# A change to a kernel

A Trainium2 kernel in Tile for eight cores. Each change is traced through the code before it is run; then its result is given, and at the end why.

## The inputs

From the reference program:

~~~python
D_MODEL = 1024
BATCH = 1
SEQ = 1024
DEPTH = 1
A_WIDTH = 256
A_GROUPS = 4
A_GDIM = A_WIDTH // A_GROUPS
CHUNK = 128
B_WIDTH = 256
POOL_WINDOWS = (2, 4, 8, 16)
B_GROUPS = len(POOL_WINDOWS)
B_GDIM = B_WIDTH // B_GROUPS
C_HEADS = 4
C_HEAD_DIM = 64
C_VDIM = 2 * C_HEAD_DIM
C_QK_WIDTH = C_HEADS * 2 * C_HEAD_DIM
C_V_WIDTH = C_HEADS * C_VDIM
Q_BLOCK = 128
N_BUCKETS = 32
MAX_EXACT = 16
MAX_DISTANCE = 128
IN_COLS = 2 * A_WIDTH + B_WIDTH + 2 * C_QK_WIDTH + C_V_WIDTH
N_BRANCH = 3
D_FF = 2816
CONV_WIDTH = 3
EPS = 1e-6
kernel_name = 'hybrid_gated_parallel_block'
_drawn_inputs = setup_float32
def setup_float32(seed: int = 0) -> dict:
    key = jax.random.key(0)
    ks = jax.random.split(key, 24)
    L, D = DEPTH, D_MODEL
    def nrm(k, shape, scale):
        return jax.random.normal(k, shape, jnp.float32) * scale
    def gain(k, shape):
        return 1.0 + nrm(k, shape, 0.05)
    return {
        'x': nrm(ks[0], (BATCH, SEQ, D), 1.0),
        'attn_norm_g': gain(ks[1], (L, D)),
        'w_in': nrm(ks[2], (L, D, IN_COLS), D ** -0.5),
        'w_gate': nrm(ks[3], (L, D, N_BRANCH * D), D ** -0.5),
        'b_gate': nrm(ks[4], (L, N_BRANCH * D), 0.01),
        'sgu_ln_g': gain(ks[5], (L, A_WIDTH)),
        'sgu_ln_b': nrm(ks[6], (L, A_WIDTH), 0.01),
        'sgu_w': nrm(ks[7], (L, A_GROUPS, CHUNK, CHUNK), CHUNK ** -0.5),
        'sgu_b': gain(ks[8], (L, A_GROUPS, CHUNK)),
        'proj_a': nrm(ks[9], (L, A_WIDTH, D), A_WIDTH ** -0.5),
        'pool_w': nrm(ks[10], (L, B_GROUPS, B_GDIM, B_GDIM), B_GDIM ** -0.5),
        'pool_scale': gain(ks[11], (L, B_WIDTH)),
        'proj_b': nrm(ks[12], (L, B_WIDTH, D), B_WIDTH ** -0.5),
        'diff_lam': nrm(ks[13], (L, 4, C_HEAD_DIM), 0.1),
        'diff_subln_g': gain(ks[14], (L, C_VDIM)),
        'proj_c': nrm(ks[15], (L, C_V_WIDTH, D), C_V_WIDTH ** -0.5),
        'w_out': nrm(ks[16], (L, D, D), D ** -0.5),
        'ffn_norm_g': gain(ks[17], (L, D)),
        'w_up': nrm(ks[18], (L, D, 2 * D_FF), D ** -0.5),
        'conv_w': nrm(ks[19], (L, CONV_WIDTH, D_FF), CONV_WIDTH ** -0.5),
        'conv_b': nrm(ks[20], (L, D_FF), 0.01),
        'w_down': nrm(ks[21], (L, D_FF, D), D_FF ** -0.5),
        'rel_bias': nrm(ks[22], (N_BUCKETS, C_HEADS), 0.5),
        'final_norm_g': gain(ks[23], (D,)),
    }
def setup_float32(seed=0):
    import zlib
    import numpy as np
    out = dict(_drawn_inputs(seed))
    spreads = {}
    factors = {'b_gate': 8.0,
     'sgu_ln_g': 4.987,
     'sgu_ln_b': 59.285,
     'sgu_b': 3.891,
     'pool_scale': 2.778,
     'diff_lam': 8.0,
     'diff_subln_g': 2.968,
     'conv_b': 24.651,
     'ffn_norm_g': 3.481}
    for name, (base, spread) in spreads.items():
        noise = np.random.default_rng([zlib.crc32(name.encode()), seed]).standard_normal(out[name].shape)
        drawn = base * np.exp(spread * noise) if base else spread * noise
        out[name] = jnp.asarray(drawn.astype(out[name].dtype))
    for name, factor in factors.items():
        out[name] = (out[name] * factor).astype(out[name].dtype)
    return out
def setup_inputs():
    return {k: jnp.asarray(v).astype(jnp.bfloat16) for k, v in setup_float32(0).items()}
~~~

## The kernel

This version passes the check below. Parts that the changes do not touch are left out, as marked.

~~~python
import math
import ml_dtypes
import numpy as np
import concourse.bass as bass
from concourse import mybir
from concourse.kernels.custom_comms.operand import DstId, remote_transfer
from concourse.libnrt import PhysicalAddress, logical_to_physical_core_id
from concourse.replica_groups import get_dma_mask_from_physical
BF = mybir.dt.bfloat16
F32 = mybir.dt.float32
ACT = mybir.ActivationFunctionType
ALU = mybir.AluOpType
AX = mybir.AxisListType
GROUP = [list(range(8))]
NBF = ml_dtypes.bfloat16
NEG = -1e30
def input_shard_spec():
    return {
        "rel_bias": (None, ("core_a", "core_b")),
        "w_down": (None, "hbm", None),
        "conv_w": (None, None, "hbm"),
        "conv_b": (None, "hbm"),
    }
def _bucket(r):
    n = max(r, 0)
    if n < 16:
        return n
    v = 16 + int(np.float32(np.log(np.float32(n) / np.float32(16))) / np.float32(math.log(8.0)) * np.float32(16))
    return min(v, 31)
def _consts():
    cb = np.zeros((128, 448), np.float32)
# ... lines 32 to 37 left out
    oh = np.zeros((2, 33, 512), np.float32)
    for j in range(2):
        for side in range(2):
            for b in range(2):
                delta = 0 if side == 0 else 64 * (2 * j - 1)
                for n in range(127):
                    r = 128 * (1 - b) + delta + 63 - n
                    col = (side * 2 + b) * 128 + n
                    if r < 0:
                        oh[j, 32, col] = 1.0
                    else:
                        oh[j, _bucket(r), col] += 1.0
                        oh[j, 31, col] -= 1.0
    pc = np.zeros((8, 128, 40), np.float32)
    wins = (2, 4, 8, 16)
    for c in range(8):
        for p in range(128):
            for blk in range(2):
                w = wins[2 * blk + p // 64]
                for t in range(16):
                    pc[c, p, blk * 16 + t] = w / min(t + 1, w) if c == 0 else 1.0
                pc[c, p, 37 + blk] = 1.0 / w
            pc[c, p, 32] = 0.0 if c == 0 else 1.0
            odd = c % 2 == 1
            pc[c, p, 33] = 1.0 if odd else 0.0
            pc[c, p, 34] = 1.0 if (not odd and c > 0) else 0.0
            pc[c, p, 35] = 1.0 if (odd and c > 1) else 0.0
            pc[c, p, 36] = 0.0 if odd else 1.0
            pc[c, p, 39] = 0.125
    return cb.astype(NBF), oh.astype(NBF), pc
def _peer(arm, r):
    return logical_to_physical_core_id(arm.logical - arm.logical % 8 + r, arm.node_id_4)
def _mask(arm, a, b):
    return get_dma_mask_from_physical(_peer(arm, a), _peer(arm, b))
def _bits(m):
    return bin(m).count("1")
def kernel(tc, ins, outs):
    nc = tc.nc
    out = outs[0]
    V, S, G, T = nc.vector, nc.scalar, nc.gpsimd, nc.tensor
    cb_np, oh_np, pc_np = _consts()
    cb_d = nc.inline_tensor(cb_np)
    oh_d = nc.inline_tensor(oh_np)
    pc_d = nc.inline_tensor(pc_np)
    pid = nc.partition_id()
    def send(cc, arm, r, dst_rank, src, dst):
        me = arm.logical % 8
        pa = PhysicalAddress.from_phys(_peer(arm, dst_rank))
        m = _mask(arm, me, dst_rank)
        return remote_transfer(dst_ids=[DstId(rid=pa.rid, pnc=pa.pnc)], dma_engine_mask=m, remote_sem=r.sem, src=src, dst=dst)
    def a2a(dst, src):
        with tc.collective(replica_groups=GROUP, shared_outs=[dst[:]], sems=1, alternate_barrier_sems=True) as cc:
            (r,) = cc.sems
            inc = cc.remote_dma_broadcast_einops(dst[:], src[:], remote_sem=r, rearrange="R p S f -> S p R f")
            cc.wait_inc(r, inc, acquire=[dst[:]])
    def pair(dst, src):
        with tc.collective(replica_groups=GROUP, shared_outs=[dst[:]], sems=1, alternate_barrier_sems=True) as cc:
            (r,) = cc.sems
            for arm in tc.SwitchCoreId([mybir.EngineType.Pool], n=128):
                me = arm.logical % 8
                cc.remote_dma_fused([send(cc, arm, r, me ^ 1, src[:], dst[:])])
                n = _bits(_mask(arm, me, me ^ 1))
            cc.wait_inc(r, n, acquire=[dst[:]])
    loads = []
    def after(i, *deps):
        for d in deps:
            tc.add_manual_dep(
                i.ins,
                d.ins.name,
                mybir.DependencyInfo(mybir.DependencyClass.Sync, mybir.DependencyReason.DATA),
                reason="load pacing",
            )
    def order(i, dep):
        tc.add_manual_dep(
            i.ins,
            dep.ins.name,
            mybir.DependencyInfo(mybir.DependencyClass.NoSync, mybir.DependencyReason.SCHED_ONLY),
            reason="queue order",
        )
    last_small = [None]
    def chained(dst, src, dep=None):
        i = nc.sync.dma_start(dst, src)
        if dep is not None:
            after(i, dep)
        if last_small[0] is not None:
            order(i, last_small[0])
        last_small[0] = i
    def load(dst, src, gate=2, dep=None):
        i = nc.sync.dma_start(dst, src)
        if dep is not None:
            after(i, dep)
        if len(loads) >= gate:
            after(i, loads[-gate])
        loads.append(i)
        return i
    with (
        tc.sbuf_pool(name="wt", bufs=1) as wt,
        tc.sbuf_pool(name="sb", bufs=1) as sb,
        tc.sbuf_pool(name="sb2", bufs=2) as sb2,
        tc.tile_pool(name="dr", bufs=1, space=bass.MemoryType.DRAM) as dr,
    ):
        x_sb = sb.tile([128, 1024], BF, name="x_sb")
        cb = sb.tile([128, 448], BF, name="cb")
        prA = sb.tile([8, 128], BF, name="prA")
        prB = sb.tile([72, 128], BF, name="prB")
        pc = sb.tile([128, 40], F32, name="pc")
        xs = sb.tile([128, 4, 1024], BF, name="xs")
        xv = ins["x"][0].rearrange("(m r j t) d -> r j t m d", r=2, j=2, t=64)
        for p in range(2):
            for r in range(2):
                nc.sync.dma_start(xs[64 * r : 64 * r + 64, 2 * p : 2 * p + 2, :], xv[r][bass.ds(pid % 2, 1), :, 2 * p : 2 * p + 2, :].rearrange("o t m d -> (o t) m d"))
        nc.sync.dma_start(x_sb[:], ins["x"][0, bass.ds(pid * 128, 128), :])
        nc.sync.dma_start(cb[:, 0:128], cb_d[:, 0:128])
        nc.scalar.dma_start(prA[:], ins["attn_norm_g"].rearrange("o (k p) -> (o k) p", p=128))
        ident = cb[:, 0:128]
        jmat = cb[0:64, 128:256]
        tri = cb[:, 256:384]
        e2 = cb[:, 384:448]
        mhalf = sb.tile([128, 8], F32, name="mhalf")
        warm = sb.tile([128, 1], F32, name="warm")
        ones = sb.tile([1, 128], BF, name="ones")
        V.memset(mhalf[:], -0.5)
        V.memset(warm[:], 1.0)
        V.memset(ones[:], 1.0)
        dummy = sb.tile([128, 512], BF, name="dummy")
        V.memset(dummy[:], 1.0)
        G.tensor_tensor(warm[:], warm[:], mhalf[:, 0:1], op=ALU.pow)
        warm2 = sb.tile([128, 1], F32, name="warm2")
        S.activation(warm2[:], mhalf[:, 0:1], ACT.Gelu)
        wabA = wt.tile([128, 8, 512], BF, name="wabA", tag="wab0")
        wabB = wt.tile([128, 8, 256], BF, name="wabB", tag="wab1")
        w_in = ins["w_in"][0].rearrange("(k p) n -> p k n", p=128)
        wqkv = wt.tile([128, 3, 8, 128], BF, name="wqkv")
        head = pid // 2
        def load_qkv(i, **kw):
            load(wqkv[:, i, :, :], w_in[:, :, bass.ds(head * 128 + (768 + 512 * i), 128)], **kw)
        sguw = sb.tile([128, 4, 128], BF, name="sguw")
        lng = sb.tile([128, 256], BF, name="lng")
        lnb = sb.tile([128, 256], BF, name="lnb")
        bs = sb.tile([1, 512], BF, name="bs")
        nc.gpsimd.dma_start(bs[:], ins["sgu_b"].rearrange("o g t -> o (g t)"))
        relb = sb.tile([33, 1], BF, name="relb")
        V.memset(relb[:], NEG)
        nc.gpsimd.dma_start(relb[0:32, :], ins["rel_bias"][:, :])
        oh = sb.tile([33, 512], BF, name="oh")
        nc.sync.dma_start(oh[:], oh_d[bass.ds(pid % 2, 1), :, :].rearrange("o p f -> (o p) f"))
        load_qkv(1)
        load_qkv(0)
        dl = sb.tile([128, 256], BF, name="dl")
        pwd = sb.tile([128, 2, 128], BF, name="pwd")
        V.memset(pwd[:], 0.0)
        pwv = ins["pool_w"][0].rearrange("(b g) c d -> g c b d", g=2)
        bgv = ins["b_gate"].rearrange("o (k p) -> (o k) p", p=128)
        rvd = dr.tile([1, 512], BF, name="rvd")
        rvs = sb.tile([1, 512], BF, name="rvs")
        hank = sb.tile([64, 4, 64], BF, name="hank")
        rvap = rvd[:]
        def load_mid(dep, dep1):
            for i in range(2):
                load(wabA[:, 4 * i : 4 * i + 4, :], w_in[:, 4 * i : 4 * i + 4, 0:512])
                order(loads[-1], loads[-2])
            load_qkv(2)
            order(loads[-1], loads[-2])
            order(nc.sync.dma_start(cb[:, 128:448], cb_d[:, 128:448]), loads[-1])
            order(nc.sync.dma_start(dl[:], ins["diff_lam"].rearrange("o a d -> o (a d)").partition_broadcast(128)), loads[-1])
            load(wabB[:], w_in[:, :, 512:768])
            order(loads[-1], loads[-2])
            last_small[0] = loads[-1]
        def load_small(dep):
            wgv = ins["w_gate"][0].rearrange("(k p) n -> p k n", p=128)
            load(wg[0][:], wgv[:, :, bass.ds(head * 256, 256)], dep=dep)
            order(loads[-1], last_small[0])
            last_small[0] = loads[-1]
            chained(sguw[:], ins["sgu_w"][0].rearrange("g t s -> t g s"))
            chained(lng[:], ins["sgu_ln_g"][0:1, :].partition_broadcast(128))
            chained(lnb[:], ins["sgu_ln_b"][0:1, :].partition_broadcast(128))
            for g in range(2):
                q = 64 * g
                chained(pwd[q : q + 64, :, q : q + 64], pwv[g])
            chained(pc[:], pc_d[bass.ds(pid, 1), :, :].rearrange("o p f -> (o p) f"))
        wg = [wt.tile([128, 8, 256], BF, name=f"wg{i}") for i in range(3)]
        pall = wt.tile([128, 8, 1024], BF, name="pall")
        pa, pb, pcw = pall[:, 0:2, :], pall[:, 2:4, :], pall[:, 4:8, :]
        wo = [wt.tile([128, 2, 1024], BF, name=f"wo{i}") for i in range(4)]
        fg = sb.tile([128, 1024], BF, name="fg")
        par = pid % 2
        fgroups = [(0, 2), (2, 2), (4, 2), (6, 2), (8, 3)]
        wup = [[None, None] for _ in fgroups]
# ... lines 226 to 228 left out
        def load_up(gi, half, dep=None):
            f0, nf = fgroups[gi]
            tag = {2: ("wg0", "wg1"), 3: ("wo0", "wo1"), 4: ("wab0", "wab1")}.get(gi, (f"wup{gi}_0", f"wup{gi}_1"))[half]
            w = wt.tile([128, 8, 128 * nf], BF, name=f"wup{gi}_{half}", tag=tag)
            load(w[:], wupv[:, :, bass.ds(par * 1408 + (2816 * half + 128 * f0), 128 * nf)], dep=dep)
            wup[gi][half] = w
        def load_down(gi, dep=None):
            f0, nf = fgroups[gi]
            wd = wt.tile([128, nf, 1024], BF, name=f"wdn{gi}", tag="wo2" if gi == 3 else f"wdn{gi}")
            load(wd[:], wdv[:, f0 : f0 + nf, :], dep=dep)
            wdn[gi] = wd
        def load_rest(dep, dep1):
            wgv = ins["w_gate"][0].rearrange("(k p) n -> p k n", p=128)
            for i in range(1, 3):
                load(wg[i][:], wgv[:, :, bass.ds(head * 256 + 1024 * i, 256)], dep=(None, dep1, None)[i])
                if i == 1:
                    order(loads[-1], last_small[0])
            load(pa, ins["proj_a"][0].rearrange("(k p) n -> p k n", p=128))
            load(pb, ins["proj_b"][0].rearrange("(k p) n -> p k n", p=128))
            pcv = ins["proj_c"][0].rearrange("(k p) n -> p k n", p=128)
            for i in range(2):
                load(pcw[:, 2 * i : 2 * i + 2, :], pcv[:, 2 * i : 2 * i + 2, :])
            wov = ins["w_out"][0].rearrange("(k p) n -> p k n", p=128)
            for i in range(4):
                load(wo[i][:], wov[:, 2 * i : 2 * i + 2, :])
            load_up(0, 0)
            load_up(0, 1)
        def rms(x_ap, rows, name, n_out, eps=1e-6):
            junk = sb.tile([128, 1024], BF, name="junk", tag="junk")
            ss = sb.tile([rows, 1], F32, name=f"ss_{name}")
            rr = sb.tile([rows, 1], F32, name=f"rr_{name}")
            S.activation(junk[0:rows, :], x_ap, ACT.Square, scale=1.0 / 32.0, accum_out=ss[:])
            G.tensor_scalar(ss[:], ss[:], eps, None, op0=ALU.add)
            G.tensor_tensor(rr[:], ss[:], mhalf[0:rows, 0:1], op=ALU.pow)
            return rr
        with (
            tc.sbuf_pool(name="ea", bufs=1) as ea,
            tc.psum_pool(name="psS", bufs=2) as psS,
            tc.psum_pool(name="psM", bufs=2) as psM,
            tc.psum_pool(name="psG", bufs=2) as psGt,
        ):
            def mt(shape, dt=F32):
                return psM.tile(shape, dt, name="m", tag="m")
            def gt(shape, dt=F32):
                return psGt.tile(shape, dt, name="g", tag="g")
            dps = gt([128, 512])
            for i in range(7):
                T.matmul(dps[:], lhsT=dummy[:, 0:128], rhs=dummy[:], start=True, stop=True)
            gps = mt([128, 8], BF)
            T.transpose(gps[:], prA[:], cb[0:8, 0:8])
            ag = sb.tile([128, 8], F32, name="ag")
            V.tensor_copy(ag[:], gps[:])
            dg = sb.tile([128, 5, 128], BF, name="dg")
            ss5 = sb.tile([128, 5], F32, name="ss5")
            r5 = sb.tile([128, 5], F32, name="r5")
            hraw = ea.tile([128, 8, 512], BF, name="hraw")
            hkt = ea.tile([128, 8, 512], BF, name="hkt")
            hT = sb.tile([128, 8, 128], BF, name="hT")
            def sqs(c, src, dep):
                junk = sb.tile([128, 1024], BF, name="junk", tag="junk")
                i = S.activation(junk[:], src, ACT.Square, scale=1.0 / 32.0, accum_out=ss5[:, c : c + 1])
                if dep is not None:
                    order(i, dep)
                return i
            def sqv(c, src, dep):
                junkv = sb.tile([128, 1024], BF, name="junkw", tag="junkw")
                i = V.scalar_tensor_tensor(junkv[:], src, 1.0 / 1024.0, src, op0=ALU.mult, op1=ALU.mult, accum_out=ss5[:, c : c + 1])
                order(i, dep)
                return i
            ls = sqs(0, xs[:, 0, :], None)
            lv = None
            for p in range(2):
                da = psS.tile([128, 4, 256], F32, name="sp", tag="sp")
                db = [(mt, gt)[p]([128, 2, 256]) for _ in range(2)]
                for k in range(8):
                    dst = da[:, k, :] if k < 4 else db[(k - 4) // 2][:, k % 2, :]
                    for m in range(2):
                        lt = T.matmul(dst[:, 128 * m : 128 * m + 128], lhsT=xs[:, 2 * p + m, 128 * k : 128 * k + 128], rhs=ident, start=True, stop=True)
                ts = slice(256 * p, 256 * p + 256)
                i = V.tensor_tensor(hraw[:, 0:4, ts], da[:], ag[:, 0:4].unsqueeze(2).broadcast_to([128, 4, 256]), op=ALU.mult)
                if lv is not None:
                    order(i, lv)
                lv = i
                for k in range(4, 8):
                    i = S.activation(hraw[:, k, ts], db[(k - 4) // 2][:, k % 2, :], ACT.Copy, scale=ag[:, k : k + 1])
                    order(i, ls)
                    ls = i
            cpa = ls
            lv = sqv(2, xs[:, 2, :], sqv(1, xs[:, 1, :], lv))
            ls = sqs(4, x_sb[:], sqs(3, xs[:, 3, :], ls))
            V.tensor_scalar(r5[:], ss5[:], 1e-6, None, op0=ALU.add)
            rpow = G.tensor_tensor(r5[:], r5[:], mhalf[:, 0:5], op=ALU.pow)
            for m in range(5):
                V.tensor_scalar(dg[:, m, :], ident, r5[:, m : m + 1], None, op0=ALU.mult)
            kp = mt([128, 512])
            qp = mt([128, 512])
            last = lt
            for dst, w in ((kp, 1), (qp, 0)):
                for k in range(8):
                    if w == 0 and k == 6:
                        rbp = gt([128, 512])
                        for m in range(4):
                            rbm = T.matmul(rbp[:, 128 * m : 128 * m + 128], lhsT=dummy[:, 0:128], rhs=dg[:, m, :], start=True, stop=True)
                            if m == 0:
                                order(rbm, last)
                        oa = psS.tile([128, 8, 128], F32, name="sp", tag="sp")
                        ob_ = gt([128, 3, 128])
                        for kk_ in range(8):
                            d_ = oa[:, kk_, :] if kk_ < 5 else ob_[:, kk_ - 5, :]
                            last = T.matmul(d_, lhsT=x_sb[:, 128 * kk_ : 128 * kk_ + 128], rhs=dg[:, 4, :], start=True, stop=True)
                            if kk_ == 0:
                                order(last, rbm)
                    qlast = T.matmul(dst[:], lhsT=wqkv[:, w, k, :], rhs=hraw[:, k, :], start=k == 0, stop=k == 7)
                    order(qlast, last)
                    last = qlast
            rb = sb.tile([128, 512], BF, name="rb")
            S.activation(rb[:], rbp[:], ACT.Copy)
            V.tensor_tensor(hT[:, 0:5, :], oa[:, 0:5, :], ag[:, 0:5].unsqueeze(2).broadcast_to([128, 5, 128]), op=ALU.mult)
            for k in range(5, 8):
                S.activation(hT[:, k, :], ob_[:, k - 5, :], ACT.Copy, scale=ag[:, k : k + 1])
            for br in range(3):
                order(S.dma_start(prB[8 + 2 * br : 10 + 2 * br, :], ins["b_gate"].rearrange("o (k p) -> (o k) p", p=128)[bass.ds(head * 2 + 8 * br, 2), :]), cpa)
            order(G.dma_start(prB[14:16, :], ins["pool_scale"].rearrange("o (k p) -> (o k) p", p=128)), rpow)
            order(G.dma_start(prB[0:8, :], ins["ffn_norm_g"].rearrange("o (k p) -> (o k) p", p=128)), rpow)
            order(G.dma_start(prB[16:17, :], ins["diff_subln_g"][:, :]), rpow)
            order(G.dma_start(prB[17:50, :], ins["conv_w"].rearrange("o w (f p) -> (o w f) p", p=128)), rpow)
            order(G.dma_start(prB[50:61, :], ins["conv_b"].rearrange("o (f p) -> (o f) p", p=128)), rpow)
            load_mid(None, None)
            def wabk(k, a, b):
                return wabA[:, k, a:b] if b <= 512 else wabB[:, k, a - 512 : b - 512]
            uvp = psS.tile([128, 2, 512], F32, name="sp", tag="sp")
            up = uvp[:, 0, 0:256].rearrange("p (b t) -> p b t", b=2)
            for b in range(2):
                for k in range(8):
                    order(T.matmul(up[:, b, :], lhsT=wabk(k, 128 * b, 128 * b + 128), rhs=hT[:, k, :], start=k == 0, stop=k == 7), qlast)
            uT = ea.tile([128, 2, 128], BF, name="uT")
            S.activation(uT[:], up, ACT.Gelu)
            vp = uvp[:, 1, 0:256]
            for k in range(8):
                last = T.matmul(vp, lhsT=hT[:, k, :], rhs=wabk(k, 256, 512), start=k == 0, stop=k == 7)
            rvp = gt([1, 512])
            rvm = T.matmul(rvp[:], lhsT=relb[:], rhs=oh[:], start=True, stop=True)
            S.activation(rvs[:], rvp[:], ACT.Copy)
            chained(rvd[:], rvs[:])
            chained(hank[:], bass.AP(tensor=rvap.tensor, offset=rvap.offset, ap=[[1, 64], [128, 4], [1, 64]]))
            vg = ea.tile([128, 256], F32, name="vg")
            gelu1 = S.activation(vg[:], vp, ACT.Gelu)
            zb = ea.tile([128, 2, 144], F32, name="zb")
            zl = ea.tile([128, 2, 16], F32, name="zl")
            zr = ea.tile([128, 2, 16], F32, name="zr")
            V.memset(zr[:], 0.0)
            kk = ea.tile([128, 512], BF, name="kk")
            kp2 = ea.tile([128, 512], BF, name="kp2")
            kv = ea.tile([128, 512], BF, name="kv")
            vp2 = ea.tile([128, 512], BF, name="vp2")
            kev = V.tensor_tensor(kk[:], kp[:], rb[:], op=ALU.mult)
            load_small(kev)
            qbd = ea.tile([128, 8, 128], BF, name="qbd")
            G.memset(qbd[0:64, :, 64:128], 0.0)
            G.memset(qbd[64:128, :, 0:64], 0.0)
            for h in range(2):
                hs = slice(64 * h, 64 * h + 64)
                qd = V.scalar_tensor_tensor(qbd[hs, :, hs], qp[hs, :].rearrange("p (b t) -> p b t", b=8), 0.125, rb[hs, :].rearrange("p (b t) -> p b t", b=8), op0=ALU.mult, op1=ALU.mult)
            hd = qd
            for q in range(4):
                hs = slice(2 * q, 2 * q + 2)
                hd0, hd = hd, V.tensor_tensor(hkt[:, hs, :], hraw[:, hs, :], rb[:].unsqueeze(1).broadcast_to([128, 2, 512]), op=ALU.mult)
                order(hd, hd0)
            vvp = gt([128, 4, 128])
            for m in range(4):
                for k in range(8):
                    vm = T.matmul(vvp[:, m, :], lhsT=hraw[:, k, 128 * m : 128 * m + 128], rhs=wqkv[:, 2, k, :], start=k == 0, stop=k == 7)
                    if m == k == 0:
                        order(vm, last)
            zp = mt([128, 2, 128])
            for b in range(2):
                for k in range(8):
                    T.matmul(zp[:, b, :], lhsT=wabk(k, 512 + 128 * b, 640 + 128 * b), rhs=hT[:, k, :], start=k == 0, stop=k == 7)
            S.activation(zb[:, :, 16:144], zp[:], ACT.Copy)
            V.tensor_copy(zl[:], zb[:, :, 128:144])
            vev = V.tensor_tensor(kv[:].rearrange("p (m d) -> p m d", m=4), vvp[:], r5[:, 0:4].unsqueeze(2).broadcast_to([128, 4, 128]), op=ALU.mult)
            order(vev, hd)
            with tc.collective(replica_groups=GROUP, shared_outs=[kp2[:], vp2[:], zr[:]], sems=2, alternate_barrier_sems=True) as cc:
                rk, rv = cc.sems
                for arm in tc.SwitchCoreId([mybir.EngineType.Pool], n=128):
# ... lines 414 to 416 left out
                    cc.wait_inc(rk, n, acquire=[kp2[:]])
                    cc.remote_dma_fused([send(cc, arm, rv, me ^ 1, kv[:], vp2[:])])
                    if me < 7:
                        cc.remote_dma_fused([send(cc, arm, rv, me + 1, zl[:], zr[:])])
                    if me > 0:
                        n += _bits(_mask(arm, me - 1, me))
                    cc.wait_inc(rv, n, acquire=[vp2[:], zr[:]])
            pps = gt([128, 61], BF)
            after(T.transpose(pps[:], prB[0:61, :], cb[0:61, 0:61]), qlast)
            pT = sb.tile([128, 61], F32, name="pT")
            V.tensor_copy(pT[:], pps[:])
            fgn, bgt, psc = pT[:, 0:8], pT[:, 8:14], pT[:, 14:16]
            cw, cbias = pT[:, 17:50], pT[:, 50:61]
            hbg = sb.tile([128, 6], F32, name="hbg")
            V.tensor_scalar(hbg[:], bgt, 0.5, None, op0=ALU.mult)
            sg = sb.tile([128, 1], F32, name="sg")
            V.tensor_scalar(sg[:], pT[:, 16:17], 0.8, None, op0=ALU.mult)
            load_rest(kev, vev)
            dlv = dl[:].rearrange("p (a b d) -> p a b d", a=2, b=2)
            lpr = sb.tile([128, 2, 64], F32, name="lpr")
            order(V.tensor_tensor(lpr[:], dlv[:, :, 0, :], dlv[:, :, 1, :], op=ALU.mult), kev)
            lsum = sb.tile([128, 2], F32, name="lsum")
            V.tensor_reduce(lsum[:], lpr[:], axis=AX.X, op=ALU.add)
            lexp = sb.tile([128, 2], F32, name="lexp")
            after(S.activation(lexp[:], lsum[:], ACT.Exp), gelu1)
            cvec = sb.tile([128, 1], F32, name="cvec")
            V.memset(cvec[:], 1.0)
            V.tensor_scalar(cvec[64:128, :], lexp[64:128, 1:2], lexp[64:128, 0:1], 0.2, op0=ALU.subtract, op1=ALU.subtract)
            ysend = ea.tile([128, 8, 64], BF, name="ysend")
            yc = ea.tile([128, 8, 64], BF, name="yc")
            ss8 = sb.tile([128, 4], F32, name="ss8")
            r8 = sb.tile([128, 4], F32, name="r8")
            ks, vs = (kk, kp2), (kv, vp2)
            gsab = ea.tile([128, 8, 256], BF, name="gsab", tag="hsend0")
            gsc = ea.tile([128, 8, 128], BF, name="gsc")
            tgab = ea.tile([128, 8, 256], BF, name="tgab", tag="hall0")
            tgcc = ea.tile([128, 8, 128], BF, name="tgcc")
            tgc = ea.tile([128, 3, 8, 128], BF, name="tgc")
# ... lines 455 to 457 left out
            def gates(i):
                br, b = divmod(i, 2)
                gp = gt([128, 512])
                for k in range(8):
                    gm = T.matmul(gp[:], lhsT=wg[br][:, k, 128 * b : 128 * b + 128], rhs=hkt[:, k, :], start=k == 0, stop=k == 7)
                    if i == 5:
                        if k == 5:
                            order(gm, last_av[0])
                        g5.append(gm)
                dst = gsab[:, :, 64 * i : 64 * i + 64] if br < 2 else gsc[:, :, 64 * b : 64 * b + 64]
                last_tanh[0] = S.activation(dst, gp[:].rearrange("p (s t) -> p s t", s=8), ACT.Tanh, bias=hbg[:, i : i + 1], scale=0.5)
            us_ = [None, None]
            yss = []
            def unpack(src, br, off, copy):
                for b in range(2):
                    o = tgc[:, br].rearrange("p (h b) (j t) -> p b h j t", b=2, j=2)[:, b]
                    u = us_[b] = copy(o, src[:, :, off + 64 * b : off + 64 * b + 64].rearrange("p (h j) t -> p h j t", j=2))
                return u
            acc = ea.tile([128, 8, 128], BF, name="acc")
            mg = ea.tile([128, 8, 128], BF, name="mg", tag="qbd")
            last_pr = [None]
            def project(pp, q, w, y, nk, dep=None):
                for b in range(4):
                    blk = 4 * q + b
                    for k in range(nk):
                        mm = T.matmul(pp[:, b, :], lhsT=w[:, k, 128 * blk : 128 * blk + 128], rhs=y(k), start=k == 0, stop=k == nk - 1)
                        if dep is not None and b == 0 and k == 0:
                            after(mm, dep)
                        if b == k == 0 and last_pr[0] is not None:
                            order(mm, last_pr[0])
                last_pr[0] = mm
                return pp
            def gated_ab(q):
                qs = slice(4 * q, 4 * q + 4)
                for br, w, y in ((0, pa, yaT), (1, pb, ybT)):
                    pp = pab[q][br]
                    if br == 0:
                        order(V.scalar_tensor_tensor(acc[:, qs], tgc[:, 0, qs], 1.0, pp, op0=ALU.add, op1=ALU.mult), yss[2])
                    else:
                        tmp = sb2.tile([128, 4, 128], BF, name="gtmp")
                        order(V.scalar_tensor_tensor(tmp[:], tgc[:, 1, qs], 1.0, pp, op0=ALU.add, op1=ALU.mult), yss[2])
                        G.tensor_tensor(acc[:, qs], acc[:, qs], tmp[:], op=ALU.add)
            reds, Ps, aTs = {}, {}, {}
            osb = ea.tile([128, 4, 128], F32, name="osb")
            def att_a(i):
                n = 64 * (i + 1)
                sp = psS.tile([128, 2, 512], F32, name="sp", tag="sp")
                for side in range(2):
                    T.matmul(sp[:, side, 0:n], lhsT=qbd[:, i, :], rhs=ks[side][:, 0:n], start=True, stop=False)
                    if i == 0:
                        T.matmul(sp[:, side, 0:64], lhsT=jmat, rhs=hank[:, 2 * side + 1, :], start=False, stop=True)
                    else:
                        T.matmul(sp[:, side, n - 128 : n], lhsT=jmat, rhs=hank[:, 2 * side : 2 * side + 2, :], start=False, stop=True)
                nm = sb2.tile([128, 1], F32, name="nm", bufs=3)
                reds[i] = V.tensor_reduce(nm[:], sp[:, :, 0:n], axis=AX.XY, op=ALU.max, negate=True)
                P = sb2.tile([128, 2, 512], BF, name="P", bufs=3)
                if i % 2 == 0:
                    V.memset(P[:, :, n : n + 64], 0.0)
                rs = sb2.tile([128, 1], F32, name="rs", bufs=3)
                last_exp[0] = S.activation(P[:, :, 0:n], sp[:, :, 0:n], ACT.Exp, bias=nm[:, 0:1], accum_out=rs[:])
                ri = sb2.tile([128, 1], F32, name="ri", bufs=3)
                V.reciprocal(ri[:], rs[:])
                C = sb2.tile([128, 64], BF, name="C", bufs=3)
                V.tensor_scalar(C[:], e2, ri[:, 0:1], cvec[:, 0:1], op0=ALU.mult, op1=ALU.mult)
                Ps[i] = (P, C)
            def att_b(i):
                P, C = Ps[i]
                m_n = (i + 2) // 2
                at = mt([128, 8, 64])
                for side in range(2):
                    for m in range(m_n):
                        T.matmul(at[:, side * m_n + m, :], lhsT=P[:, side, 128 * m : 128 * m + 128], rhs=C[:], start=True, stop=True)
                if i % 2 == 1:
                    aTs[i // 2] = sb2.tile([128, 8, 2, 64], BF, name="aT", bufs=2)
                last_at[0] = V.tensor_copy(aTs[i // 2][:, 0 : 2 * m_n, i % 2, :], at[:, 0 : 2 * m_n, :])
            def out_pair(j, aT, src):
                ob = mt([128, 128])
                nk = 2 * (j + 1)
                avs = []
                for idx in range(nk):
                    side, m = divmod(idx, j + 1)
                    last_av[0] = T.matmul(ob[:], lhsT=src(aT, idx), rhs=vs[side][:, 128 * m : 128 * m + 128], start=idx == 0, stop=idx == nk - 1)
                    avs.append(last_av[0])
                junk = sb2.tile([128, 128], BF, name="junk2")
                last_sq[0] = S.activation(junk[:], ob[:], ACT.Square, scale=1.0 / math.sqrt(128.0), accum_out=ss8[:, j : j + 1])
                S.activation(osb[:, j, :], ob[:], ACT.Copy)
                return avs[0]
            def att_c(j):
                return out_pair(j, aTs[j], lambda t, idx: t[:, idx, :, :].rearrange("p b t -> p (b t)"))
            def finish(lo, hi):
# ... lines 548 to 551 left out
                on = sb2.tile([128, 2, 128], BF, name="on")
# ... lines 553 to 563 left out
            st = sb.tile([128, 6], F32, name="st")
            mv = sb.tile([128, 2], F32, name="mv")
            after(V.bn_stats(st[:], vg[:]), reds[6])
            V.bn_aggr(mv[:], st[:])
            vr = sb.tile([128, 1], F32, name="vr")
# ... lines 569 to 572 left out
            vn = ea.tile([128, 256], BF, name="vn")
# ... lines 574 to 577 left out
            wsT = sb.tile([128, 4, 128], BF, name="wsT")
# ... lines 579 to 583 left out
            yaT = sb.tile([128, 2, 128], BF, name="yaT")
# ... lines 585 to 599 left out
            s2 = ea.tile([128, 2, 144], F32, name="s2")
            s4 = ea.tile([128, 2, 144], F32, name="s4")
            s8 = ea.tile([128, 144], F32, name="s8")
            s16 = ea.tile([128, 144], F32, name="s16")
# ... lines 604 to 607 left out
            pTm = ea.tile([128, 2, 128], BF, name="pTm")
# ... lines 609 to 617 left out
            at10s = psS.tile([128, 2, 512], F32, name="sp", tag="sp")
            at10 = at10s[:, 0, 0:256].rearrange("p (s b t) -> p s b t", s=2, b=2)
            for i in range(2):
                P, C = Ps[i]
                for side in range(2):
                    T.matmul(at10[:, side, i, :], lhsT=P[:, side, 0:128], rhs=C[:], start=True, stop=True)
            aT10 = sb2.tile([128, 8, 2, 64], BF, name="aT", bufs=2)
# ... lines 625 to 648 left out
            ybps = psS.tile([128, 2, 512], F32, name="sp", tag="sp")
            ybp = ybps[:, 0, 0:256].rearrange("p (b t) -> p b t", b=2)
            ybT = sb.tile([128, 2, 128], BF, name="ybT")
# ... lines 652 to 660 left out
            q1 = psS.tile([128, 2, 512], F32, name="sp", tag="sp")
# ... lines 662 to 670 left out
            trs = psS.tile([128, 2, 512], F32, name="sp", tag="sp")
            xo0 = psS.tile([128, 2, 512], F32, name="sp", tag="sp")
            xo = [xo0[:, 0, :], gt([128, 256])[:], gt([128, 256])[:]]
            xcols = ((0, 512), (512, 768), (768, 1024))
            def w_out(n, k):
                T.matmul(xo[n], lhsT=mg[:, k, :], rhs=wo[k // 2][:, k % 2, xcols[n][0] : xcols[n][1]], start=k == 0, stop=k == 7)
            pps2 = [project(mt([128, 4, 128]), q, pcw, lambda k: yc[:, 2 * k : 2 * k + 2, :], 4) for q in range(2)]
            for q in range(2):
                pp = pps2[q]
                gated_ab(q)
                for e in range(2):
                    k0 = 4 * q + 2 * e
                    tmp = sb2.tile([128, 2, 128], BF, name="gtmp2")
# ... lines 684 to 702 left out
            ssf = sb.tile([128, 2], F32, name="ssf")
            ssv = sb.tile([128, 1], F32, name="ssv")
            r2 = sb.tile([128, 1], F32, name="r2")
            x1b = sb.tile([128, 1024], BF, name="x1b")
            dg2 = sb.tile([128, 128], BF, name="dg2")
            hO = sb.tile([128, 8, 128], BF, name="hO")
            hP = sb.tile([128, 8, 128], BF, name="hP")
            def square(n):
                sl = slice(512 * n, 512 * n + 512)
                junk = sb.tile([128, 1024], BF, name="junk", tag="junk")
                return S.activation(junk[:, sl], x1b[:, sl], ACT.Square, scale=1.0 / 32.0, accum_out=ssf[:, n : n + 1])
# ... lines 714 to 728 left out
            hl = sb.tile([128, 8, 2], BF, name="hl")
            hlc = V.tensor_copy(hl[:], hO[:, :, 126:128])
            order(square(1), eva)
            junkv = sb.tile([128, 512], BF, name="junkv")
# ... lines 733 to 739 left out
            rec = sb.tile([128, 8, 2], BF, name="rec")
            V.memset(rec[:], 0.0)
            ro = sb.tile([128, 128], BF, name="ro")
            rp = sb.tile([128, 128], BF, name="rp")
            rrec = sb.tile([128, 2], BF, name="rrec")
# ... lines 745 to 759 left out
        with tc.tile_pool(name="la", bufs=1, reuse_waits="tile") as la:
            gu = la.tile([128, 11, 2, 128], BF, name="gu")
            with (
                tc.tile_pool(name="psA", bufs=8, space=bass.MemoryType.PSUM, reuse_waits="tile") as psA,
            ):
                dacc = {}
                def down(f, blk, n):
                    gi = min(f // 2, 4)
                    return T.matmul(dacc[blk][n][:], lhsT=gu[:, f, blk, :], rhs=wdn[gi][:, f - 2 * gi, 512 * n : 512 * n + 512], start=f == 0, stop=f == 10)
                NOWN = 4
                BANKS = ((0, 1), (2, 3), (4, 5), (6, 7))
                def own_first(f, gp, uq, hook=False):
                    gi = min(f // 2, 4)
                    fs = slice(128 * (f - 2 * gi), 128 * (f - 2 * gi) + 128)
                    for k in range(8):
                        og = T.matmul(gp[:, 132:260], lhsT=wup[gi][0][:, k, fs], rhs=hO[:, k, :], start=k == 0, stop=k == 7)
                    if hook:
                        order(T.matmul(fbt[7][:, 256:384], lhsT=dummy[:, 0:128], rhs=dg2[:], start=True, stop=True), og)
                    for k in range(8):
                        last = T.matmul(uq[:, 1, :], lhsT=wup[gi][1][:, k, fs], rhs=hO[:, k, :], start=k == 0, stop=k == 7)
                    return last
                for f in range(11):
                    gi = min(f // 2, 4)
                    fo = 128 * (f - 2 * gi)
                    if f == 0:
                        fbt = [psA.tile([128, 512], F32, name="fb", tag="b") for _ in range(8)]
# ... lines 786 to 795 left out
                        hx = la.tile([128, 8, 260], BF, name="hx")
# ... lines 797 to 806 left out
                        th = la.tile([128, 2, 8, 2], BF, name="th")
# ... lines 808 to 811 left out
                        r2x = la.tile([128, 260], BF, name="r2x")
                        V.tensor_copy(r2x[:, 132:260], ro[:])
                        V.tensor_copy(r2x[:, 2:130], rp[:])
                        tr_ = la.tile([128, 2, 2], BF, name="tr_")
# ... lines 816 to 822 left out
                    else:
                        if f == NOWN:
                            dacc[0] = [psA.tile([128, 512], F32, name=f"da1{n}", tag="b") for n in range(2)]
                        gp = psA.tile([128, 512], F32, name="gp", tag="b")
                        uq = psA.tile([128, 2, 128], F32, name="uq", tag="b")
# ... lines 828 to 839 left out
                    gs = la.tile([128, 260], F32, name="gs", bufs=2)
                    V.tensor_tensor(gs[:], gp[:, 0:260], r2x[:], op=ALU.mult)
                    gv = gs[:].rearrange("p (b t) -> p b t", b=2)
                    cv = la.tile([128, 2, 128], F32, name="cv", bufs=2)
# ... lines 844 to 846 left out
                    ge = la.tile([128, 2, 128], F32, name="ge", bufs=2)
# ... lines 848 to 851 left out
                    else:
                        us = la.tile([128, 2, 128], F32, name="us", bufs=2)
# ... lines 854 to 861 left out
                part = la.tile([128, 1024], BF, name="part")
                prec = la.tile([128, 1024], BF, name="prec")
# ... lines 864 to 866 left out
                y = la.tile([128, 1024], F32, name="y")
                xp = la.tile([128, 1024], F32, name="xp")
                ssz = la.tile([128, 1], F32, name="ssz")
                ssz1 = la.tile([128, 1], F32, name="ssz1")
                ssz2 = la.tile([128, 1], F32, name="ssz2")
                r3 = la.tile([128, 1], F32, name="r3")
# ... lines 873 to 875 left out
                for i, (c0, c1) in enumerate(cols):
                    da = psA.tile([128, c1 - c0], F32, name=f"dq{i}", tag="b")
# ... lines 878 to 889 left out
                    junk = sb.tile([128, 1024], BF, name="junk", tag="junk")
                    if i < 2:
                        S.activation(junk[:, sl], y[:, sl], ACT.Square, scale=1.0 / 32.0, accum_out=(ssz, ssz1)[i][:])
                    else:
                        junk2 = la.tile([128, 128], BF, name="junk2")
                        V.scalar_tensor_tensor(junk2[:], y[:, sl], 1.0 / 1024.0, y[:, sl], op0=ALU.mult, op1=ALU.mult, accum_out=ssz2[:])
                V.tensor_scalar(r3[:], ssz[:, 0:1], ssz2[:, 0:1], 1e-6, op0=ALU.add, op1=ALU.add)
                yf = la.tile([128, 512], F32, name="yf")
# ... lines 898 to 900 left out
            yo = la.tile([128, 1024], BF, name="yo")
# ... lines 902 to 909 left out
            gat = wt.tile([128, 8, 1024], BF, name="gat", tag="pall")
# ... lines 911 to 928 left out
~~~

## The check

Each version is built for the chip and then run in the instruction-level simulator with its race detector on. The run must end, and the outputs must be finite and agree with the reference within bounds. A version can fail by a data race, a semaphore race, a deadlock, NaN or inf, wrong values, a read of memory that it has not written, or a refusal by the build. The simulator fills memory that was never written with NaN and refuses most reads of bytes that still belong to an earlier tile. Tile gives a tile its slot at its first write; tiles of one tag take their slots in the order in which the code first writes them, while other ready work may be reordered; a deadlock over slots is found when the kernel is built.

## Change 1, to the kernel above

~~~diff
--- before.py
+++ after.py
@@ -141,13 +141,20 @@
         prA = sb.tile([8, 128], BF, name="prA")
         prB = sb.tile([72, 128], BF, name="prB")
         pc = sb.tile([128, 40], F32, name="pc")
+        w_in = ins["w_in"][0].rearrange("(k p) n -> p k n", p=128)
+        wabA = wt.tile([128, 8, 512], BF, name="wabA", tag="wab0")
+        wabB = wt.tile([128, 8, 256], BF, name="wabB", tag="wab1")
+        chained(cb[:, 0:128], cb_d[:, 0:128])
+        chained(wabA[:, 0:4, :], w_in[:, 0:4, 0:512])
         xs = sb.tile([128, 4, 1024], BF, name="xs")
         xv = ins["x"][0].rearrange("(m r j t) d -> r j t m d", r=2, j=2, t=64)
         for p in range(2):
             for r in range(2):
-                nc.sync.dma_start(xs[64 * r : 64 * r + 64, 2 * p : 2 * p + 2, :], xv[r][bass.ds(pid % 2, 1), :, 2 * p : 2 * p + 2, :].rearrange("o t m d -> (o t) m d"))
-        nc.sync.dma_start(x_sb[:], ins["x"][0, bass.ds(pid * 128, 128), :])
-        nc.sync.dma_start(cb[:, 0:128], cb_d[:, 0:128])
+                chained(xs[64 * r : 64 * r + 64, 2 * p : 2 * p + 2, :], xv[r][bass.ds(pid % 2, 1), :, 2 * p : 2 * p + 2, :].rearrange("o t m d -> (o t) m d"))
+        wqkv = wt.tile([128, 3, 8, 128], BF, name="wqkv")
+        head = pid // 2
+        chained(wqkv[:, 1], w_in[:, :, bass.ds(head * 128 + 1280, 128)])
+        chained(x_sb[:], ins["x"][0, bass.ds(pid * 128, 128), :])
         nc.scalar.dma_start(prA[:], ins["attn_norm_g"].rearrange("o (k p) -> (o k) p", p=128))
         ident = cb[:, 0:128]
         jmat = cb[0:64, 128:256]
@@ -164,11 +171,6 @@
         G.tensor_tensor(warm[:], warm[:], mhalf[:, 0:1], op=ALU.pow)
         warm2 = sb.tile([128, 1], F32, name="warm2")
         S.activation(warm2[:], mhalf[:, 0:1], ACT.Gelu)
-        wabA = wt.tile([128, 8, 512], BF, name="wabA", tag="wab0")
-        wabB = wt.tile([128, 8, 256], BF, name="wabB", tag="wab1")
-        w_in = ins["w_in"][0].rearrange("(k p) n -> p k n", p=128)
-        wqkv = wt.tile([128, 3, 8, 128], BF, name="wqkv")
-        head = pid // 2
         def load_qkv(i, **kw):
             load(wqkv[:, i, :, :], w_in[:, :, bass.ds(head * 128 + (768 + 512 * i), 128)], **kw)
         sguw = sb.tile([128, 4, 128], BF, name="sguw")
@@ -180,9 +182,9 @@
         V.memset(relb[:], NEG)
         nc.gpsimd.dma_start(relb[0:32, :], ins["rel_bias"][:, :])
         oh = sb.tile([33, 512], BF, name="oh")
-        nc.sync.dma_start(oh[:], oh_d[bass.ds(pid % 2, 1), :, :].rearrange("o p f -> (o p) f"))
-        load_qkv(1)
         load_qkv(0)
+        order(loads[-1], last_small[0])
+        order(nc.sync.dma_start(oh[:], oh_d[bass.ds(pid % 2, 1), :, :].rearrange("o p f -> (o p) f")), loads[-1])
         dl = sb.tile([128, 256], BF, name="dl")
         pwd = sb.tile([128, 2, 128], BF, name="pwd")
         V.memset(pwd[:], 0.0)
@@ -193,10 +195,9 @@
         hank = sb.tile([64, 4, 64], BF, name="hank")
         rvap = rvd[:]
         def load_mid(dep, dep1):
-            for i in range(2):
-                load(wabA[:, 4 * i : 4 * i + 4, :], w_in[:, 4 * i : 4 * i + 4, 0:512])
-                order(loads[-1], loads[-2])
             load_qkv(2)
+            order(loads[-1], loads[-2])
+            load(wabA[:, 4:8, :], w_in[:, 4:8, 0:512])
             order(loads[-1], loads[-2])
             order(nc.sync.dma_start(cb[:, 128:448], cb_d[:, 128:448]), loads[-1])
             order(nc.sync.dma_start(dl[:], ins["diff_lam"].rearrange("o a d -> o (a d)").partition_broadcast(128)), loads[-1])
@@ -314,33 +315,42 @@
                     order(i, ls)
                     ls = i
             cpa = ls
-            lv = sqv(2, xs[:, 2, :], sqv(1, xs[:, 1, :], lv))
-            ls = sqs(4, x_sb[:], sqs(3, xs[:, 3, :], ls))
-            V.tensor_scalar(r5[:], ss5[:], 1e-6, None, op0=ALU.add)
-            rpow = G.tensor_tensor(r5[:], r5[:], mhalf[:, 0:5], op=ALU.pow)
-            for m in range(5):
-                V.tensor_scalar(dg[:, m, :], ident, r5[:, m : m + 1], None, op0=ALU.mult)
+            lv = sqv(3, xs[:, 3, :], sqv(1, xs[:, 1, :], lv))
+            ls = sqs(4, x_sb[:], sqs(2, xs[:, 2, :], ls))
+            for c0, c1 in ((0, 3), (3, 5)):
+                V.tensor_scalar(r5[:, c0:c1], ss5[:, c0:c1], 1e-6, None, op0=ALU.add)
+                rpow = G.tensor_tensor(r5[:, c0:c1], r5[:, c0:c1], mhalf[:, 0 : c1 - c0], op=ALU.pow)
+                for m in range(c0, c1):
+                    V.tensor_scalar(dg[:, m, :], ident, r5[:, m : m + 1], None, op0=ALU.mult)
             kp = mt([128, 512])
             qp = mt([128, 512])
             last = lt
             for dst, w in ((kp, 1), (qp, 0)):
                 for k in range(8):
-                    if w == 0 and k == 6:
-                        rbp = gt([128, 512])
-                        for m in range(4):
-                            rbm = T.matmul(rbp[:, 128 * m : 128 * m + 128], lhsT=dummy[:, 0:128], rhs=dg[:, m, :], start=True, stop=True)
-                            if m == 0:
-                                order(rbm, last)
-                        oa = psS.tile([128, 8, 128], F32, name="sp", tag="sp")
-                        ob_ = gt([128, 3, 128])
-                        for kk_ in range(8):
-                            d_ = oa[:, kk_, :] if kk_ < 5 else ob_[:, kk_ - 5, :]
-                            last = T.matmul(d_, lhsT=x_sb[:, 128 * kk_ : 128 * kk_ + 128], rhs=dg[:, 4, :], start=True, stop=True)
-                            if kk_ == 0:
-                                order(last, rbm)
                     qlast = T.matmul(dst[:], lhsT=wqkv[:, w, k, :], rhs=hraw[:, k, :], start=k == 0, stop=k == 7)
                     order(qlast, last)
                     last = qlast
+            load_mid(None, None)
+            vvp = gt([128, 4, 128])
+            oa = psS.tile([128, 8, 128], F32, name="sp", tag="sp")
+            ob_ = gt([128, 3, 128])
+            rbp = psS.tile([128, 512], F32, name="sp", tag="sp")
+            for m in range(4):
+                for k in range(8):
+                    vm = T.matmul(vvp[:, m, :], lhsT=hraw[:, k, 128 * m : 128 * m + 128], rhs=wqkv[:, 2, k, :], start=k == 0, stop=k == 7)
+                    if k == 0:
+                        order(vm, last)
+                last = vm
+                if m == 2:
+                    for b in range(4):
+                        rbm = T.matmul(rbp[:, 128 * b : 128 * b + 128], lhsT=dummy[:, 0:128], rhs=dg[:, b, :], start=True, stop=True)
+                        order(rbm, last)
+                    for k in range(8):
+                        om = T.matmul(oa[:, k, :] if k < 5 else ob_[:, k - 5, :], lhsT=x_sb[:, 128 * k : 128 * k + 128], rhs=dg[:, 4, :], start=True, stop=True)
+                        if k == 0:
+                            order(om, rbm)
+                    last = om
+            qlast = last
             rb = sb.tile([128, 512], BF, name="rb")
             S.activation(rb[:], rbp[:], ACT.Copy)
             V.tensor_tensor(hT[:, 0:5, :], oa[:, 0:5, :], ag[:, 0:5].unsqueeze(2).broadcast_to([128, 5, 128]), op=ALU.mult)
@@ -353,17 +363,15 @@
             order(G.dma_start(prB[16:17, :], ins["diff_subln_g"][:, :]), rpow)
             order(G.dma_start(prB[17:50, :], ins["conv_w"].rearrange("o w (f p) -> (o w f) p", p=128)), rpow)
             order(G.dma_start(prB[50:61, :], ins["conv_b"].rearrange("o (f p) -> (o f) p", p=128)), rpow)
-            load_mid(None, None)
             def wabk(k, a, b):
                 return wabA[:, k, a:b] if b <= 512 else wabB[:, k, a - 512 : b - 512]
-            uvp = psS.tile([128, 2, 512], F32, name="sp", tag="sp")
-            up = uvp[:, 0, 0:256].rearrange("p (b t) -> p b t", b=2)
+            up = psS.tile([128, 2, 512], F32, name="sp", tag="sp")[:, 0, 0:256].rearrange("p (b t) -> p b t", b=2)
             for b in range(2):
                 for k in range(8):
                     order(T.matmul(up[:, b, :], lhsT=wabk(k, 128 * b, 128 * b + 128), rhs=hT[:, k, :], start=k == 0, stop=k == 7), qlast)
             uT = ea.tile([128, 2, 128], BF, name="uT")
             S.activation(uT[:], up, ACT.Gelu)
-            vp = uvp[:, 1, 0:256]
+            vp = psS.tile([128, 2, 512], F32, name="sp", tag="sp")[:, 0, 0:256]
             for k in range(8):
                 last = T.matmul(vp, lhsT=hT[:, k, :], rhs=wabk(k, 256, 512), start=k == 0, stop=k == 7)
             rvp = gt([1, 512])
@@ -394,20 +402,14 @@
                 hs = slice(2 * q, 2 * q + 2)
                 hd0, hd = hd, V.tensor_tensor(hkt[:, hs, :], hraw[:, hs, :], rb[:].unsqueeze(1).broadcast_to([128, 2, 512]), op=ALU.mult)
                 order(hd, hd0)
-            vvp = gt([128, 4, 128])
-            for m in range(4):
-                for k in range(8):
-                    vm = T.matmul(vvp[:, m, :], lhsT=hraw[:, k, 128 * m : 128 * m + 128], rhs=wqkv[:, 2, k, :], start=k == 0, stop=k == 7)
-                    if m == k == 0:
-                        order(vm, last)
             zp = mt([128, 2, 128])
             for b in range(2):
                 for k in range(8):
                     T.matmul(zp[:, b, :], lhsT=wabk(k, 512 + 128 * b, 640 + 128 * b), rhs=hT[:, k, :], start=k == 0, stop=k == 7)
             S.activation(zb[:, :, 16:144], zp[:], ACT.Copy)
             V.tensor_copy(zl[:], zb[:, :, 128:144])
-            vev = V.tensor_tensor(kv[:].rearrange("p (m d) -> p m d", m=4), vvp[:], r5[:, 0:4].unsqueeze(2).broadcast_to([128, 4, 128]), op=ALU.mult)
-            order(vev, hd)
+            for m in range(4):
+                vev = S.activation(kv[:, 128 * m : 128 * m + 128], vvp[:, m, :], ACT.Copy, scale=r5[:, m : m + 1])
             with tc.collective(replica_groups=GROUP, shared_outs=[kp2[:], vp2[:], zr[:]], sems=2, alternate_barrier_sems=True) as cc:
                 rk, rv = cc.sems
                 for arm in tc.SwitchCoreId([mybir.EngineType.Pool], n=128):
~~~

### Trace

1. The hunks, in order.
 - Hunk 1: `w_in`, `wabA`, `wabB`, `wqkv` and `head` move up. The opening sync loads go through `chained`: cb columns 0:128, wabA blocks 0:4, four xs pieces, wqkv slot 1, x_sb.
 - Hunk 2: the old definitions go.
 - Hunk 3: `load_qkv(1)` goes; `load_qkv(0)` and the oh load are ordered behind the chain.
 - Hunk 4: `load_mid` loads wqkv slot 2, then wabA blocks 4:8 only.
 - Hunk 5: squares of xs 2 and 3 swap engines. r5 is made in column groups 0:3 and 3:5. rbp moves from psG to psS. vvp moves up, with rbp, oa and ob_ filled between its m=2 and m=3.
 - Hunk 6: the late `load_mid` call goes; up and vp get a psS tile each.
 - Hunk 7: the late vvp goes; kv is evacuated by four ScalarE copies.

2. Names. `chained` is defined before the pools open and uses `order` and `last_small`, both already bound. `load_mid` reads `wabA`, `wqkv`, `wabB`, `dl`, `cb`, all defined by its new call. The kv copies read the `vvp` bound earlier. `uvp` is gone; the printed lines use only `up` and `vp`.

3. Is every weight byte still written before its read in program order?
 - wabA: `chained(wabA[:, 0:4, :], w_in[:, 0:4, 0:512])` plus `load(wabA[:, 4:8, :], w_in[:, 4:8, 0:512])` cover k 0..7.
 - wqkv: slot 1 has column start head*128+1280, and 768+512=1280. Slot 0 comes from `load_qkv(0)`, slot 2 from `load_mid`.
 - vvp reads slot 2, and `load_mid(None, None)` stands on the line before `vvp = gt(...)`. Had it stayed at its old place, the read would precede the write; it was moved, so this closes.
 - oh is still loaded ahead of `rvm`.

4. Load pacing by hand.
 - After `load_qkv(0)`, `loads`=[q0], so `order(loads[-1], last_small[0])` hangs q0 behind x_sb.
 - In `load_mid`, `load_qkv(2)` sees length 1, below gate 2, so it has no Sync edge; `loads[-2]` is q0 and exists.
 - wabA 4:8 sees length 2 and waits for q0. wabB waits for q2.
 - `last_small[0]` becomes wabB, so the rvd and hank DMAs follow it. Every edge points to an earlier instruction, and none of these loads waits for compute. No cycle.

5. Squares and r5. ss5 columns: 0 ScalarE, 1 VectorE, 2 ScalarE, 3 VectorE, 4 ScalarE; each is written once.
 - Trip (0,3): add on r5[:,0:3], pow with mhalf[:,0:3], dg 0..2. Trip (3,5): two columns, mhalf[:,0:2], dg 3 and 4. Shapes agree.
 - GpSimd pow stays in SBUF. Its inputs come from VectorE, so Tile's cross-engine dependency covers them. `rpow` ends as the second pow and serves only as a queue-order anchor.

6. The psS tag: two slots of 4 KiB, two banks each. Code order of first writes is da(p=0), da(p=1), rbp, oa, up, vp, then the att_a tiles.
 - The tile() call for oa precedes rbp, but the slot is taken at the first write. By hand, only k==0 of oa is ordered after rbm. If another oa write came earlier, rbp and oa would still both fit in the two slots.
 - rbp and oa need da(p=0) and da(p=1) read by VectorE and only that: closed by the `hraw[:, 0:4, ts]` multiplies.
 - up needs one of rbp (read by the rb copy) and oa (read by `hT[:, 0:5, :]`); vp needs the other. Both wait for hT anyway, and neither reader needs up or vp.
 - The first att_a tiles need the two Gelus, which need no attention result. No slot cycle.

7. The psG tag: two one-bank slots. Order: dps, db, db (p=1), vvp, ob_, rvp, pps.
 - vvp and ob_ take the slots of the two db tiles, freed by the ScalarE hraw copies.
 - Question: vvp now stays live until the kv copies, which come later in the code than rvp; can rvp starve? ob_ frees after `hT[:, 5:8]`, so a slot from the free pool suffices.
 - Were rvp instead to wait for vvp's slot, its release needs only the kv copies, which depend on vvp and r5. The added copies carry no `order` edge, and `order(vev, hd)` is removed, so nothing ties them behind the rvs copy. No cycle either way.

8. The psM tag: gps, db, db, kp, qp, zp. kp and qp hold both slots until rb exists, because kk multiplies by rb. rb needs rbp, which lives in psS, and dg, which needs no psM tile. zp then takes a slot freed by kk or qbd. Closed.

9. The TensorE chain. `last`=lt leads to the kp and qp groups. vvp trip m=0: 8 matmuls, k=0 after the final qp. m=1 and m=2 follow; then four rbm after m=2's final vm; om k=0 after rbm; m=3's k=0 after om k=7. Finally `qlast` is m=3's vm.
 - vvp is 4*128 fp32 = 2048 bytes, exactly one bank. The Trainium skill's PSUM page says a starting matmul clears written-bits over that bank in the quadrants it writes.
 - m=1's start therefore must not fall inside m=0's group. `if k == 0: order(vm, last)` puts each start after the previous group's final matmul, and within a group all matmuls touch the same bytes.
 - The interposed rbp, oa and ob_ lie in other banks; their matmuls are single start/stop groups and accumulate nothing.

10. Bank conflicts. ScalarE reads vvp[:, 0, :] while TensorE might be at m=3 of the same bank? In program order all 32 vvp matmuls precede the first kv copy, and Tile serializes same-bank accesses of two engines within a tensor, so the copy waits for all. up and vp, formerly different banks of one tile, are now separate tiles; live tiles never share a bank.

11. New operands and values. `S.activation(kv[...], vvp[:, m, :], ACT.Copy, scale=r5[:, m : m + 1])` reads PSUM, writes bf16 SBUF and has an fp32 [128,1] scale, all legal for ScalarE. Partition p of block m is column 128m+p of hraw, with scale r5[p,m], as the broadcast multiply gave.
 - `send(... kv[:], vp2[:])` reads all four column blocks, so it waits for all four copies.
 - `vev` is now the fourth copy; its later use is the pacing edge in `load_rest(kev, vev)`, which points backward. The kev dependency in `load_small(kev)` is unaffected.
 - The rb sum over dummy ones and dg blocks 0..3 is unchanged.

12. Left-out lines 414 to 416 hold the first collective send, and `finish`, att_a's users and the tail are partly unseen; nothing printed there changes.

13. Weighing: no certain fault was met. The riskiest access is vvp's early read of wqkv slot 2 and its long hold on a psG slot. The first is closed by `load_mid(None, None)` directly above it, the second by ob_'s release through the hT copies. The expectation is a build without a slot cycle and unchanged values; the residual risk lies in scheduler behaviour around the new order edges.

Verdict before the run: it passes the check (chance of passing: 84 in 100).

### Result

The version passed the check.

## Why change 1 passed

A near version read memory that it had not written, or went out of bounds:

~~~text
concourse.bass_interp.WorkerFailure: Worker process crashed during simulation: 1 (exit code 1), 2 (exit code 1), 3 (exit code 1), 4 (exit code 1), 5 (exit code 1), 6 (exit code 1), 7 (exit code 1), 8 (exit code 1)
Worker 1 raised RuntimeError: Attempt to read data for sbuf tensor wqkv_129 (id: 14) accessed memory that's uninitialized
(The other workers' errors are in this exception's `raised`, and on stderr.)
~~~

From that version to this one:

~~~diff
--- before.py
+++ after.py
@@ -331,4 +331,5 @@
                     order(qlast, last)
                     last = qlast
+            load_mid(None, None)
             vvp = gt([128, 4, 128])
             oa = psS.tile([128, 8, 128], F32, name="sp", tag="sp")
@@ -363,5 +364,4 @@
             order(G.dma_start(prB[17:50, :], ins["conv_w"].rearrange("o w (f p) -> (o w f) p", p=128)), rpow)
             order(G.dma_start(prB[50:61, :], ins["conv_b"].rearrange("o (f p) -> (o f) p", p=128)), rpow)
-            load_mid(None, None)
             def wabk(k, a, b):
                 return wabA[:, k, a:b] if b <= 512 else wabB[:, k, a - 512 : b - 512]
~~~

The riskiest place is the moved `vvp` block. Its matmuls take `rhs=wqkv[:, 2, k, :]`, and the only write of that slot is `load_qkv(2)` inside `load_mid`. In this version `load_mid(None, None)` stands directly above `vvp = gt([128, 4, 128])`. The load is therefore traced first, and the matmuls become readers that wait for it.

The near version differs only in where that call stands. There it came after the `prB` loads, below all 32 `vvp` matmuls, so the write was traced after its reads. No read-after-write edge could be formed, and the later load could only be made to wait for the readers. Its run stopped with "accessed memory that's uninitialized" on `wqkv_129`.

The message does not name the slot or the instruction. It is slot 2 through `vvp`: slots 1 and 0 are loaded earlier by `chained(wqkv[:, 1], ...)` and `load_qkv(0)`, and moving only the call that loads slot 2 removed the fault.

In the kernel before the change, the late call was safe because `vvp` was filled further down, after `hkt`.

The deciding rule is that Tile takes dependencies from traced accesses, so a write must be traced before its read. Here the code's order shows it, and the near version's message supports it.

On a chip. No chip run of this version is shown, and a pass in the simulator leaves that open.

The trace in hindsight. The forecast was right. Step 3 decided it: it tied the `vvp` read of slot 2 to `load_mid(None, None)` on the line before, and foresaw that the old place would put the read before the write, as the near version's message bears out. Recounted, one claim of step 9 is false: the printed edges do not put the start of the `m=3` group after the last matmul of `m=2`. That start is ordered after the `om` of `k=7`, but only the `om` of `k=0` is ordered by hand after `rbm`, and the `om` of `k=7` writes `ob_`, another tile, so no edge leads from it back to `m=2`. Tile adds only queue order between TensorE accesses of one bank, which keeps the `vvp` matmuls in traced order, and that is the order that step 9 needs. The pass settles step 7's doubt about `rvp`'s slot while `vvp` stays live, and step 13's doubt about the new order edges, for the build and simulator only. Step 12 rested on left-out lines when it placed the first send there, and gave no verdict on them.

To carry over. When a block of matmuls is moved up in a Tile kernel, check that the call which traces the load of each operand slice still stands above it, including loads hidden in a helper such as `load_mid`.
